# A change to a kernel

A Trainium2 kernel in Tile. Each change is traced through the code before it is run; then its result is given, and at the end why.

## The inputs

From the reference program:

~~~python
D_MODEL = 1024
BATCH = 1
SEQ = 256
DEPTH = 2
HEAD_DIM = 64
POOL_WIDTH = D_MODEL // 4
POOL_WINDOWS = (2, 4, 8, 16)
N_POOL_GROUPS = len(POOL_WINDOWS)
POOL_GROUP_DIM = POOL_WIDTH // N_POOL_GROUPS
CONV_WIDTH = (3 * D_MODEL) // 8
CONV_KERNEL = 31
SGU_WIDTH = D_MODEL - POOL_WIDTH - CONV_WIDTH
SGU_HEADS = SGU_WIDTH // HEAD_DIM
CHUNK = 128
D_MIX = POOL_WIDTH + CONV_WIDTH + SGU_WIDTH
D_IN = POOL_WIDTH + 2 * CONV_WIDTH + 2 * SGU_WIDTH
D_FF = ((8 * D_MODEL // 3 + 127) // 128) * 128
N_EXPERTS = 8
TOP_K = 2
D_FF_EXPERT = 7 * D_MODEL // 2
N_MOD = 6
EPS = 1e-6
CTX_LEN = 256
GRID_W = 64
HG_WIDTH = D_MODEL // 2
HG_DIM = 128
HG_HEADS = HG_WIDTH // HG_DIM
CHUNK_2 = 64
DA_WIDTH = D_MODEL // 4
DA_HEADS = 4
DA_V = DA_WIDTH // DA_HEADS
DA_QK = DA_V // 2
DA_QK_WIDTH = DA_HEADS * 2 * DA_QK
Q_BLOCK = 128
ROPE_THETA = 10000.0
ROPE_AXIS_DIM = DA_QK // 2
FT_WIDTH = D_MODEL // 4
FT_GROUPS = 4
MIX_WIDTH = HG_WIDTH + DA_WIDTH + FT_WIDTH
def setup_inputs(seed=0):
    out = dict(first_inputs(seed))
    for name, value in second_inputs(seed + 1).items():
        if name != "x":
            out[name + "_2"] = value
    return out
def setup_inputs(seed=0):
    import zlib
    import numpy as np
    out = dict(_drawn_inputs(seed))
    spreads = {}
    factors = {'conv_b': 5.903,
     'conv_ln_b': 4.011,
     'router_b': 4.011,
     'norm_g_2': 3.037,
     'hg_lb_logits_2': 8.0,
     'hg_onorm_2': 8.0,
     'da_subln_2': 8.0}
    for name, (base, spread) in spreads.items():
        noise = np.random.default_rng([zlib.crc32(name.encode()), seed]).standard_normal(out[name].shape)
        drawn = base * np.exp(spread * noise) if base else spread * noise
        out[name] = __import__('jax').numpy.asarray(drawn.astype(out[name].dtype))
    for name, factor in factors.items():
        out[name] = (out[name] * factor).astype(out[name].dtype)
    return out
~~~

## The kernel

This version passes the check below. Parts that the changes do not touch are left out, as marked.

~~~python
import math
from contextlib import ExitStack
import numpy as np
import concourse.bass as bass
import concourse.tile as tile
from concourse import mybir
F32 = mybir.dt.float32
F32R = mybir.dt.float32r
I32 = mybir.dt.int32
U8 = mybir.dt.uint8
AF = mybir.ActivationFunctionType
ALU = mybir.AluOpType
AX = mybir.AxisListType
P = 128
D = 1024
T = 256
DEPTH = 2
EPS = 1e-6
CONV_K = 31
HALO = CONV_K // 2
KO = [0, 1, 5, 6, 7, 2, 3, 4]
KO2 = [6, 7, 4, 5, 0, 1, 2, 3]
LEVELS = [64, 32, 16, 8, 4, 2, 1]
N_EXP = 8
LB_LAYER = 1
W_BUFS, H_BUFS, S_BUFS = (4, 4), (4, 3), (12, 21, 6, 8)
K_BUFS, G_BUFS, M_BUFS, A_BUFS, T_BUFS = (4, 3), (3, 3), (8, 5), (2, 2), (2, 1, 1)
PP_SPEC = []
for _l in range(2):
    PP_SPEC += [(f"gm{_l}", 8), (f"gf{_l}", 8), (f"psc{_l}", 2), (f"cw{_l}", 93), (f"cb{_l}", 3),
                (f"clg{_l}", 3), (f"clb{_l}", 3), (f"sb{_l}", 6), (f"g0_{_l}", 8), (f"g2_{_l}", 8),
                (f"ab{_l}", 32), (f"mb{_l}", 32)]
PP_SPEC += [("c", 8), ("c2", 16), ("rw", 64)]
PP_OFF = {}
_o = 0
for _n, _w in PP_SPEC:
    PP_OFF[_n] = (_o, _w)
    _o += _w
PP_W = _o
CC_SPEC = [("ident", 128), ("ones", 128), ("tri", 128), ("iota", 128), ("rev8", 8), ("psum", 3), ("pick1", 4), ("pick2", 8)]
CC_OFF = {}
_o = 0
for _n, _w in CC_SPEC:
    CC_OFF[_n] = (_o, _w)
    _o += _w
CC_W = _o
LATE = mybir.DependencyInfo(mybir.DependencyClass.Sync, mybir.DependencyReason.DATA)
class Mods:
    pass
class Res:
    def __init__(self, w, h, a, aw, e, sc, t, s, st, sa, sb, k, g, m):
        self.w, self.h, self.a, self.aw, self.e, self.sc, self.t = w, h, a, aw, e, sc, t
        self.s, self.st, self.sa, self.sb, self.k, self.g, self.m = s, st, sa, sb, k, g, m
        self.sl = st
        self.i = {}
    def turn(self, kind):
        pools = getattr(self, kind)
        i = self.i.get(kind, 0)
        self.i[kind] = i + 1
        return pools[i % len(pools)]
class Task:
    def __init__(self, b, gen, res, key):
        self.b, self.gen, self.res, self.key, self.at = b, gen, res, key, None
    def step(self, n=1):
        for _ in range(n):
            self.b.use(self.res, self.key)
            self.at = next(self.gen, "end")
        return self.at
    def run(self, label="end"):
        while self.at != label and self.step() != label:
            pass
class Builder:
    def __init__(self, tc, A, out, es, taps=None):
        self.tc, self.nc, self.A, self.out = tc, tc.nc, A, out
        self.taps = taps or {}
        E = es.enter_context
        def pool(name, bufs, **kw):
            return E(tc.tile_pool(name=name, bufs=bufs, **kw))
# ... lines 79 to 99 left out
        self.R = self.R0
# ... lines 101 to 104 left out
    def use(self, res, key):
        if self.key is not None:
            self.prio[self.key] = self.tc.cur_priority
        self.R, self.key = res, key
        self.tc.cur_priority = self.prio[key]
    def tile(self, pool, cols, dt=F32):
        self.n += 1
        return pool.tile([P, cols], dt, tag=pool.name, name=f"{pool.name}t{self.n}")
    @staticmethod
    def shaped(v, shape):
        v = v[:, :int(np.prod(shape))]
        if len(shape) == 2:
            v = v.rearrange("p (a b) -> p a b", a=shape[0])
        elif len(shape) == 3:
            v = v.rearrange("p (a b c) -> p a b c", a=shape[0], b=shape[1])
        return v
    def s2(self, *shape, dt=F32, pool=None):
        return self.shaped(self.tile(pool or self.R.s, 512, dt), shape)
    def st(self, *shape, dt=F32):
        return self.s2(*shape, dt=dt, pool=self.R.st)
    def sa(self, *shape, dt=F32):
        return self.s2(*shape, dt=dt, pool=self.R.sa)
    def sb(self, *shape, dt=F32):
        return self.s2(*shape, dt=dt, pool=self.R.sb)
    def k2(self, *shape):
        return self.s2(*shape, pool=self.R.k)
    def g1(self, w=256, dt=F32):
        return self.tile(self.R.g, 256, dt)[:, :w]
    def m1(self, w, dt=F32):
        return self.tile(self.R.m, 16, dt)[:, :w]
    def acc(self, *shape, kind="a"):
        return self.shaped(self.tile(self.R.turn(kind), 512), shape)
    def tp(self, *shape):
        return self.shaped(self.tile(self.R.turn("t"), 512), shape)
    ms = tp
    def dram(self, rows, cols=512):
        self.n += 1
        return self.dp.tile([rows, cols], F32, tag=f"dt{self.n}", name=f"dt{self.n}")
    def pp(self, name):
        o, w = PP_OFF[name]
        return self.ppt[:, o:o + w]
    def cc(self, name):
        o, w = CC_OFF[name]
        return self.cct[:, o:o + w]
    def tap(self, name, ap):
        if name in self.taps:
            self.nc.sync.dma_start(self.taps[name], ap)
    def tapx(self, name, xs):
        for t in range(2):
            for n in range(2):
                self.tap(f"{name}_{t}_{n}", xs[t][n])
    def wtile(self):
        return self.tile(self.R.turn("w"), 1024)
    def wload(self, dram):
        kt, n = dram.shape[1], dram.shape[2]
        v = self.wtile()[:, :kt * n].rearrange("p (k n) -> p k n", k=kt)
        self.nc.sync.dma_start(v, dram)
        return v
    def htile(self):
        return self.tile(self.R.turn("h"), 1024, F32R)
    def wparts(self, dram):
        kt, n = dram.shape[1], dram.shape[2]
        st = max(1, 1024 // n)
        for k0 in range(0, kt, st):
            ks = min(st, kt - k0)
            src = self.wload(dram[:, k0:k0 + ks])
            h, l = (self.shaped(self.htile(), (ks, n)) for _ in range(2))
            self.split(h, l, src)
            yield k0, ks, h, l
    def mm3(self, ps, lh, ll, rh, rl, first, last, start=None):
        mm = self.nc.tensor.matmul
        before = self.mark
        skip = start is not None
        i = mm(ps, lh, rh, start=start if skip else first, stop=False, skip_group_check=skip)
        if first:
            self.mark = i
            if start is False:
                self.tc.add_manual_dep(i.ins, before.ins.name, LATE, reason="order of the starts in a bank")
        mm(ps, lh, rl, start=False, stop=False, skip_group_check=skip)
        mm(ps, ll, rh, start=False, stop=last, skip_group_check=skip)
    def late(self, dma):
        self.tc.add_manual_dep(dma.ins, self.mark.ins.name, LATE, reason="buffers of loads that could go far ahead")
    def half_rsqrt(self, h, w):
        V = self.nc.vector
        j = self.m1(w, I32)
        V.tensor_scalar(j, h.bitcast(I32), -0.5, float(0x5F3759DF - 0x400000 - 2 ** 31), op0=ALU.mult, op1=ALU.add)
        y = j.bitcast(F32)
        for _ in range(3):
            t, z = self.m1(w), self.m1(w)
            V.tensor_tensor(t, y, y, op=ALU.mult)
            V.tensor_tensor(t, t, h, op=ALU.mult)
            V.scalar_tensor_tensor(z, t, 1.5, y, op0=ALU.subtract, op1=ALU.mult)
            y = z
        return y
    def rsqrt(self, x, w, n):
        h = self.m1(w)
        self.nc.vector.tensor_scalar(h, x, 0.5 / n, 0.5 * EPS, op0=ALU.mult, op1=ALU.add)
        return self.half_rsqrt(h, w)
    def sumsq(self, x, out):
        j = self.st(512)
        self.nc.scalar.activation(j, x, AF.Square, scale=math.sqrt(0.5 / D), accum_out=out)
    def rstd(self, ss):
        h = self.m1(2)
        self.nc.vector.scalar_tensor_tensor(h, ss[:, 0], 0.5 * EPS, ss[:, 1], op0=ALU.add, op1=ALU.add)
        return self.half_rsqrt(h, 2)
    def rstd_rows(self, xs):
        ss = self.m1(4).rearrange("p (n t) -> p n t", n=2)
        for t in range(2):
            for n in range(2):
                self.sumsq(xs[t][n], ss[:, n, t:t + 1])
        return self.rstd(ss)
    def split(self, out_h, out_l, src):
        self.nc.scalar.copy(out_h, src)
        self.nc.vector.tensor_sub(out_l, src, out_h)
    def xnorm(self, xs, pool=None):
        r = self.rstd_rows(xs)
        xn = [[None, None], [None, None]]
        for t in range(2):
            for n in range(2):
                y = self.s2(512, pool=pool or self.R.st)
                if n == 0:
                    self.nc.vector.tensor_scalar(y, xs[t][n], r[:, t:t + 1], None, op0=ALU.mult)
                else:
                    self.nc.scalar.activation(y, xs[t][n], AF.Copy, scale=r[:, t:t + 1])
                xn[t][n] = y
        return xn
    def affine_f32(self, ps, kp, Aff, Bff, pool=None):
        hf = self.s2(2, ps.shape[2], pool=pool or self.R.st)
        for q in range(2):
            k = 2 * kp + q
            if q == 0:
                self.nc.vector.tensor_scalar(hf[:, q], ps[:, q], Aff[:, k:k + 1], Bff[:, k:k + 1],
                                             op0=ALU.mult, op1=ALU.add)
            else:
                self.nc.scalar.activation(hf[:, q], ps[:, q], AF.Identity, scale=Aff[:, k:k + 1],
                                          bias=Bff[:, k:k + 1])
        return hf
    def affine_split(self, ps, kp, Aff, Bff, pool=None):
        hf = self.affine_f32(ps, kp, Aff, Bff)
        w = ps.shape[2]
        hh, hl = self.s2(2, w, dt=F32R, pool=pool), self.s2(2, w, dt=F32R, pool=pool)
        self.split(hh, hl, hf)
        return hh, hl
    def norm_affine(self, xs, Aff, Bff):
        xn = self.xnorm(xs)
        idn = self.cc("ident")
        H = []
# ... lines 252 to 260 left out
    def Hk(self, H, k, sl=slice(0, 256)):
        hh, hl = H[k // 2]
        return hh[:, k % 2, sl], hl[:, k % 2, sl]
    def conds(self):
        self.ct = self.cp.tile([P, 8, 32], F32, name="conds")
        self.nc.vector.memset(self.ct, 0.0)
        for name, o, n in (("c2", 0, 2), ("c", 2, 1)):
            self.nc.scalar.activation(self.ct[:, :, o:o + n], self.pp(name).rearrange("p (k c) -> p k c", k=8), AF.Silu)
    def new_mods(self, ncond, bias):
        m = Mods()
        m.nc = ncond
        m.psum = self.cc("psum")[:, 0:2] if ncond == 2 else self.cc("psum")[:, 2:3]
        m.pick = self.cc(f"pick{ncond}")
        m.bias = self.pp(bias).rearrange("p (a k) -> p a k", a=4)
        self.n += 1
        m.pp = self.cp.tile([P, 4, 8, ncond], F32, name=f"modpp{self.n}")
        m.gates = {}
        return m
    def gemv_step(self, m, c, A, name, l, grow):
        b, r = divmod(c, 6)
        if r < 4:
            self.shift_scale(m, b, r, A[f"{name}_s"][l, b, r])
        else:
            self.gate_row(m, b, r - 4, A[f"{name}_g"][l, b, r - 4], A[f"{name}_b"][l:l + 1], grow)
    def shift_scale(self, m, b, q, w_dram):
        nc, nr = self.nc, m.nc
        ps = self.acc(128)
# ... lines 288 to 301 left out
    def gate_row(self, m, b, half, w_dram, b_dram, grow):
        nc, nr = self.nc, m.nc
        V = nc.vector
        mi = 3 * b + 2
        ps = self.acc(512)
# ... lines 307 to 314 left out
        ps = self.tp(512)
# ... lines 316 to 326 left out
    def affine(self, m, which, i, gname):
        self.n += 1
        a = self.cp.tile([P, 8], F32, name=f"aff{self.n}")
        self.nc.vector.scalar_tensor_tensor(a, m.pp[:, 2 * which + 1, :, i], 1.0, self.pp(gname),
                                            op0=ALU.add, op1=ALU.mult)
        b = self.cp.tile([P, 8], F32, name=f"bff{self.n}")
        self.nc.vector.tensor_copy(b, m.pp[:, 2 * which, :, i])
        return a, b
    def proj(self, *a):
        for _ in self.proj_parts(*a):
            pass
    def proj_parts(self, H, w, n, evac, kind="a"):
        ps = [self.acc(n, kind=kind) for _ in range(2)]
        for pc in range(2):
            for k0, ks, h, l in self.wparts(w[:, pc * 4:pc * 4 + 4]):
                for t in range(2):
                    for j in range(ks):
                        k = pc * 4 + k0 + j
                        lh, ll = self.Hk(H, k, slice(t * 128, t * 128 + 128))
                        self.mm3(ps[t], lh, ll, h[:, j], l[:, j], k == 0, k == 7)
                yield
        for t in range(2):
            evac(t, ps[t])
    def glu_evac(self, ps, w=256):
        sg = self.g1()
        self.nc.scalar.activation(sg, ps[:, :256], AF.Silu)
        a = self.g1()
        self.nc.vector.tensor_mul(a, ps[:, 256:], sg)
        return a
    def ffn(self, H, gu, dn, nu, part, size=2):
        idn = self.cc("ident")
        act = {}
        secs = [range(u, min(nu, u + size)) for u in range(0, nu, size)]
        nsec = len(secs)
        def unit(u):
            ps = [self.acc(2, 256, kind="aw") for _ in range(2)]
            for pc in range(2):
                for k0, ks, h, l in self.wparts(gu[u][:, pc * 4:pc * 4 + 4]):
# ... lines 365 to 377 left out
        def down(si, n):
            sec = secs[si]
            ka, kb = 2 * sec[0], 2 * sec[-1] + 2
            ps = [self.acc(512, kind="aw") for _ in range(2)]
            for k1 in range(ka, kb, 4):
                for k0, ks, h, l in self.wparts(dn[n, :, k1:min(kb, k1 + 4)]):
# ... lines 384 to 398 left out
    def wout(self, M, w, korder, done):
# ... lines 400 to 407 left out
        for n in range(2):
            ps = [self.acc(512, kind="aw") for t in range(2)]
            for pc in range(2):
                for k0, ks, h, l in self.wparts(w[n, :, pc * 4:pc * 4 + 4]):
                    for t in range(2):
                        for j in range(ks):
                            i = pc * 4 + k0 + j
                            lh, ll = (x[:, t * 128:t * 128 + 128] for x in M[korder[i]])
                            self.mm3(ps[t], lh, ll, h[:, j], l[:, j], i == 0, i == 7)
            done(n, ps)
            yield
    def add_gated(self, xs, t, n, ps, G):
        V = self.nc.vector
        y = self.st(512)
        V.tensor_mul(y, ps, G)
        V.tensor_add(xs[t][n], y, xs[t][n])
    def mixer1(self, l, H, M):
        nc, A = self.nc, self.A
        V, S, idn = nc.vector, nc.scalar, self.cc("ident")
        mix = {}
        glu, gt = [], []
        for i in range(3):
            g = self.sa(288)
            nc.gpsimd.memset(g[:, 0:HALO], 0.0)
            nc.gpsimd.memset(g[:, HALO + T:2 * HALO + T], 0.0)
            gt.append(g)
        wa = A["win_a"][l]
        pool_a = []
        for i in range(4):
            ps = [self.acc(256) for _ in range(2)]
            for k0, ks, h, lw in self.wparts(wa[i]):
                for half in range(2):
                    for j in range(ks):
                        k = k0 + j
                        sl = slice(half * 128, half * 128 + 128)
                        if i < 3:
                            rh, rl = self.Hk(H, k)
                            self.mm3(ps[half], h[:, j, sl], lw[:, j, sl], rh, rl, k == 0, k == 7)
                        else:
                            lh, ll = self.Hk(H, k, sl)
                            self.mm3(ps[half], lh, ll, h[:, j], lw[:, j], k == 0, k == 7)
            if i < 3:
                sg = self.g1()
                S.activation(sg, ps[1], AF.Sigmoid)
                V.tensor_mul(gt[i][:, HALO:HALO + T], ps[0], sg)
            else:
                for t in range(2):
                    a = self.s2(256)
                    S.copy(a, ps[t])
                    pool_a.append(a)
            if i % 2:
                yield
            if i == 3:
                self.pooling(l, pool_a, mix)
        lng, lnb = self.k2(384), self.k2(384)
        nc.gpsimd.dma_start(lng, A["sgu_ln_g"][l:l + 1].to_broadcast([P, 384]))
        nc.gpsimd.dma_start(lnb, A["sgu_ln_b"][l:l + 1].to_broadcast([P, 384]))
        wb = A["win_b"][l]
        vln, us = [], []
        def v_evac(t, ps):
            st, mv = self.m1(6), self.m1(2)
            V.bn_stats(st, ps)
            V.bn_aggr(mv, st)
            r = self.rsqrt(mv[:, 1:2], 1, 1)
            x = self.s2(384)
            V.tensor_scalar(x, ps, mv[:, 0:1], r, op0=ALU.subtract, op1=ALU.mult)
            V.tensor_mul(x, x, lng)
            V.tensor_add(x, x, lnb)
            vln.append(x)
        def u_evac(t, ps):
            x = self.sa(384)
            S.copy(x, ps)
            us.append(x)
# ... lines 481 to 485 left out
        for j in range(2):
            nc.gpsimd.dma_start(sw[j], A["sgu_wT"][l, :, 3 * j:3 * j + 3])
        outc = []
        for t in range(2):
# ... lines 490 to 493 left out
            o = self.s2(384)
            sb = self.pp(f"sb{l}")
            for h in range(6):
                sl = slice(h * 64, h * 64 + 64)
                V.scalar_tensor_tensor(o[:, sl], pg[:, sl], sb[:, h:h + 1], us[t][:, sl], op0=ALU.add, op1=ALU.mult)
            outc.append(o)
        for c0, cn in ((0, 2), (2, 1)):
            ps = self.tp(cn, 256)
            for q in range(cn):
                for t in range(2):
                    nc.tensor.transpose(ps[:, q, t * 128:t * 128 + 128], outc[t][:, (c0 + q) * 128:(c0 + q + 1) * 128], idn)
            f = self.s2(cn, 256)
            S.copy(f, ps)
            for q in range(cn):
                mix[5 + c0 + q] = f
        yield
        cw, cb = self.pp(f"cw{l}"), self.pp(f"cb{l}")
        ys = []
        for i in range(3):
            y = self.g1()
            V.tensor_scalar(y, gt[i][:, 0:T], cw[:, i * 31:i * 31 + 1], cb[:, i:i + 1], op0=ALU.mult, op1=ALU.add)
            for j in range(1, CONV_K):
                V.scalar_tensor_tensor(y, gt[i][:, j:j + T], cw[:, i * 31 + j:i * 31 + j + 1], y,
                                       op0=ALU.mult, op1=ALU.add)
            ys.append(y)
        pt = [self.tp(384) for _ in range(2)]
        yn = []
        for t in range(2):
            for i in range(3):
                nc.tensor.transpose(pt[t][:, i * 128:i * 128 + 128], ys[i][:, t * 128:t * 128 + 128], idn)
            st, mv = self.m1(6), self.m1(2)
            V.bn_stats(st, pt[t])
            V.bn_aggr(mv, st)
            r = self.rsqrt(mv[:, 1:2], 1, 1)
            x = self.s2(384)
            V.tensor_scalar(x, pt[t], mv[:, 0:1], r, op0=ALU.subtract, op1=ALU.mult)
            yn.append(x)
        lg, lb = self.pp(f"clg{l}"), self.pp(f"clb{l}")
        for c0, cn in ((0, 2), (2, 1)):
            ps = self.tp(cn, 256)
            f = self.s2(cn, 256)
            for q in range(cn):
                i = c0 + q
                for t in range(2):
                    nc.tensor.transpose(ps[:, q, t * 128:t * 128 + 128], yn[t][:, i * 128:i * 128 + 128], idn)
                S.activation(f[:, q], ps[:, q], AF.Silu, bias=lb[:, i:i + 1], scale=lg[:, i:i + 1])
            ch, cl = self.s2(cn, 256, dt=F32R), self.s2(cn, 256, dt=F32R)
            self.split(ch, cl, f)
            for q in range(cn):
                mix[2 + c0 + q] = (ch[:, q], cl[:, q])
        M.update(mix)
        yield
    def pooling(self, l, pool_a, mix):
        nc, A = self.nc, self.A
        bands = [self.wload(A["bands"][:, t]) for t in range(2)]
        pw = self.k2(256)
        nc.gpsimd.dma_start(pw, A["pool_w"][l])
        psc = self.pp(f"psc{l}")
        o = self.s2(2, 256)
        for g2 in range(2):
            pd = self.tp(256)
            for gg in range(2):
                g = 2 * g2 + gg
                for t in range(2):
                    nc.tensor.matmul(pd[gg * 64:gg * 64 + 64], pool_a[t][:, g * 64:g * 64 + 64],
                                     bands[t][:, g], start=t == 0, stop=t == 1)
            df = self.g1()
            nc.scalar.copy(df, pd)
            po = self.tp(256)
            nc.tensor.matmul(po, pw[:, g2 * 128:g2 * 128 + 128], df, start=True, stop=True)
            nc.scalar.activation(o[:, g2], po, AF.Copy, scale=psc[:, g2:g2 + 1])
            mix[g2] = o
    def block1_mix(self, xs, m, l):
        a, b = self.affine(m, 0, 0, f"gm{l}")
        H = self.norm_affine(xs, a, b)
        self.M1 = M = {}
        yield
        yield from self.mixer1(l, H, M)
    def block1_out(self, xs, m, l):
        M = self.M1
        def done(n, ps):
            G = self.gate_bc(m, 2, 0, n)
            for t in range(2):
                self.add_gated(xs, t, n, ps[t], G)
        yield from self.wout(M, self.A["wout"][l], KO, done)
    def block1_ffn(self, xs, m):
        a, b = self.affine(m, 1, 0, "gf0")
        H = self.norm_affine(xs, a, b)
        yield
        G = [self.gate_bc(m, 5, 0, n) for n in range(2)]
        def part(si, nsec, t, n, ps):
            self.add_gated(xs, t, n, ps, G[n])
        yield from self.ffn(H, self.A["fgu"], self.A["fdn"], 11, part)
    def moe(self, xs, m):
        nc, A = self.nc, self.A
        Aff, Bff = self.affine(m, 1, 0, "gf1")
        V, S, idn, ones = nc.vector, nc.scalar, self.cc("ident"), self.cc("ones")
        xn = self.xnorm(xs, self.xpools[0])
        keep = []
        for kp in range(4):
# ... lines 594 to 599 left out
            keep.append(self.affine_f32(ps, kp, Aff, Bff, self.xpools[0]))
        rw = self.pp("rw").rearrange("p (k e) -> p k e", k=8)
        rb = self.m1(8)
        nc.gpsimd.dma_start(rb, A["router_b"][0:1].to_broadcast([P, 8]))
        lg = self.m1(16).rearrange("p (t e) -> p t e", t=2)
        for t in range(2):
# ... lines 606 to 609 left out
        def m28():
            return self.m1(16).rearrange("p (t e) -> p t e", t=2)
        def bc8(a):
            return a[:, :, None].to_broadcast([P, 2, 8])
        rev = self.cc("rev8")[:, None, :].to_broadcast([P, 2, 8])
        def top(v):
            mx = self.m1(2)
            V.tensor_reduce(mx, v, AX.X, ALU.max)
            c = m28()
            V.tensor_tensor(c, v, bc8(mx), op=ALU.is_ge)
            V.tensor_tensor(c, c, rev, op=ALU.mult)
            r = self.m1(2)
            V.tensor_reduce(r, c, AX.X, ALU.max)
            oh = m28()
            V.tensor_tensor(oh, rev, bc8(r), op=ALU.is_equal)
            return mx, oh
        m1_, oh1 = top(lg)
        l2 = m28()
        V.scalar_tensor_tensor(l2, oh1, -3.0e38, lg, op0=ALU.mult, op1=ALU.add)
        m2_, oh2 = top(l2)
        d = self.m1(2)
# ... lines 631 to 633 left out
        w1, w2 = self.m1(2), self.m1(2)
        V.tensor_scalar(w1, e2, 1.0, None, op0=ALU.add)
        V.reciprocal(w1, w1)
        V.tensor_mul(w2, e2, w1)
        cp = self.cp
        cw = cp.tile([P, 2, 8], F32, name="cw")
        sel = cp.tile([P, 2, 8], F32, name="sel")
        pos = cp.tile([P, 2, 8], F32, name="pos")
        t1 = m28()
        V.tensor_tensor(t1, oh1, bc8(w1), op=ALU.mult)
        V.tensor_tensor(cw, oh2, bc8(w2), op=ALU.mult)
        V.tensor_add(cw, cw, t1)
        V.tensor_add(sel, oh1, oh2)
        tri = self.cc("tri")
# ... lines 648 to 653 left out
        V.tensor_scalar(pos, pos, 1.0, None, op0=ALU.subtract)
        ps = self.ms(8)
# ... lines 656 to 659 left out
        cnt = cp.tile([P, 1], I32, name="cnt")
# ... lines 661 to 667 left out
        pos2 = cp.tile([P, 2, 8], F32, name="pos2")
        V.tensor_scalar(pos2, pos, 128.0, None, op0=ALU.subtract)
# ... lines 670 to 676 left out
        for n in range(2):
            G = self.gate_bc(m, 5, 0, n)
# ... lines 679 to 681 left out
    def overflow(self, xn, Aff, Bff, pos, cw, y):
        nc, A = self.nc, self.A
        V, S, idn, iota = nc.vector, nc.scalar, self.cc("ident"), self.cc("iota")
        for e in range(8):
# ... lines 686 to 690 left out
            Xh, Xl = (self.shaped(self.tile(self.R.turn("w"), 1024, F32R), (8, 128)) for _ in range(2))
# ... lines 692 to 729 left out
    def scatter(self, pn, ws, yh, yl, DT, y, n):
        nc = self.nc
        nc.scalar.activation(yh, pn, AF.Copy, scale=ws)
        nc.vector.scalar_tensor_tensor(yl, pn, ws, yh, op0=ALU.mult, op1=ALU.subtract)
        for t in range(2):
            ps = self.ms(512)
            nc.tensor.matmul(ps, DT(t), yh, start=True, stop=False)
            nc.tensor.matmul(ps, DT(t), yl, start=False, stop=True)
            nc.vector.tensor_add(y[t][n], ps, y[t][n])
    def experts(self, xn, Aff, Bff, pos, cw, y):
        nc, A = self.nc, self.A
        V, S, idn = nc.vector, nc.scalar, self.cc("ident")
        iota = self.cc("iota")
        def gather(pr):
# ... lines 744 to 748 left out
            X = []
# ... lines 750 to 761 left out
            DT = self.s2(2, 256, dt=F32R)
# ... lines 763 to 797 left out
            def down(p):
                if not pn:
                    pn.extend(self.acc(512, kind="aw") for _ in range(2))
                ah, al = act[p]
                for k1 in (0, 2):
                    for q, _, h, l in self.wparts(A["mdn"][e, :, 4 * p + k1:4 * p + k1 + 2]):
                        k = k1 + q
                        for n in range(2):
                            ns = slice(n * 512, n * 512 + 512)
                            self.mm3(pn[n], ah[:, k], al[:, k], h[:, 0, ns], l[:, 0, ns],
                                     p == 0 and k == 0, p == 6 and k == 3)
# ... lines 809 to 825 left out
    def setup(self):
        nc, A, cp = self.nc, self.A, self.cp
        self.ppt = cp.tile([P, PP_W], F32, name="ppt")
        nc.scalar.dma_start(self.ppt, A["ppk"])
        self.cct = cp.tile([P, CC_W], F32, name="cct")
        nc.scalar.dma_start(self.cct, A["ccst"])
        self.maskt = cp.tile([P, 7, P], U8, name="maskt")
        self.levt = cp.tile([P, 2, 9 * P], F32R, name="levt")
    def load_x(self, dram, late=False):
        xs = []
        for t in range(2):
            r = []
            for n in range(2):
                x = self.s2(512, pool=self.xp)
                i = self.nc.sync.dma_start(x, dram[t * 128:t * 128 + 128, n * 512:n * 512 + 512])
                if late:
                    self.late(i)
                r.append(x)
            xs.append(r)
        return xs
    def gemv_layer(self, *a):
        for c in range(12):
            self.gemv_step(a[0], c, *a[1:])
            yield
# ... lines 850 to 858 left out
        def task(gen, res, key="lead"):
            return Task(self, gen, res, key)
        def grow(l):
            def f(mi, half):
                i = 1 if mi == 2 else 3
                return A["norm_g"][l, i:i + 1, half * 512:half * 512 + 512]
            return f
# ... lines 866 to 873 left out
    def plan(self, xs, m, m2, sh, task, G0, G1, G2, G3):
        R0, R1, RM, RL = self.R0, self.R1, self.RM, self.RL
        def weave(t, *others, label="end"):
            while t.at != label and t.step() != label:
                for o, n in others:
                    o.step(n)
# ... lines 880 to 886 left out
        B = task(self.ctx_stream(m2, sh), R1, "fill")
# ... lines 888 to 913 left out
        C = task(self.ctx_keys(m2, sh), R1)
# ... lines 915 to 922 left out
    def first_end(self, xs):
        nc, V = self.nc, self.nc.vector
        r = self.rstd_rows(xs)
        for n in range(2):
            g = self.k2(512)
            nc.gpsimd.dma_start(g, self.A["final_g"][0:1, n * 512:n * 512 + 512].to_broadcast([P, 512]))
            for t in range(2):
                V.scalar_tensor_tensor(xs[t][n], xs[t][n], r[:, t:t + 1], g, op0=ALU.mult, op1=ALU.mult)
    def levels_setup(self):
        nc, A = self.nc, self.A
        w = self.wtile()[:, :7 * P].rearrange("p (a b) -> p a b", a=7)
        nc.sync.dma_start(w, A["masks"])
        nc.vector.tensor_copy(self.maskt, w)
        for d in range(2):
            for c in (slice(0, 5 * P), slice(5 * P, 9 * P)):
                w = self.wtile()[:, :c.stop - c.start]
                nc.sync.dma_start(w, A["levels"][:, d, c])
                nc.scalar.copy(self.levt[:, d, c], w)
    def ctx_stream(self, m2, sh):
        xc = self.load_x(self.A["ctx"])
        yield from self.stream2(xc, m2[0], 0, 1, sh[0], "ctx")
    def ctx_keys(self, m2, sh):
        a, b = self.affine(m2[1], 0, 1, "g0_1")
        H = self.norm_affine(self.xc, a, b)
        yield
        yield from self.mixer2(1, H, sh[1], None, "keys")
    def lat_stream(self, xs, m, l, sh):
        yield from self.stream2(xs, m, l, 0, sh, "lat")
    def gate_bc(self, m, mi, i, half):
        g = self.s2(512)
        self.late(self.nc.gpsimd.dma_start(g, m.gates[mi, half][i:i + 1].to_broadcast([P, 512])))
        return g
    def add_norm_gated(self, xs, yg, ss):
        r = self.rstd(ss)
        for t in range(2):
            for n in range(2):
                self.nc.vector.scalar_tensor_tensor(xs[t][n], yg[t][n], r[:, t:t + 1], xs[t][n], op0=ALU.mult, op1=ALU.add)
    def stream2(self, xs, m, l, i, shared, kind):
        A = self.A
        a, b = self.affine(m, 0, i, f"g0_{l}")
        H = self.norm_affine(xs, a, b)
        M = {}
# ... lines 965 to 970 left out
        def gated(t, n, y, G):
            self.sumsq(y, ss[:, n, t:t + 1])
            yg[t][n] = self.st(512)
            self.nc.vector.tensor_mul(yg[t][n], y, G)
        def done(n, ps):
            G = self.gate_bc(m, 2, i, n)
            for t in range(2):
                gated(t, n, ps[t], G)
            if n == 1:
                if kind == "ctx":
                    res[0] = self.xc = self.load_x(A["ctx"], late=True)
                self.add_norm_gated(res[0], yg, ss)
# ... lines 983 to 986 left out
        H = self.norm_affine(xs, a, b)
        ss = self.m1(4).rearrange("p (n t) -> p n t", n=2)
        ys = [[None, None], [None, None]]
        G = {}
        def part(si, nsec, t, n, ps):
            if si == 0:
                ys[t][n] = self.s2(512)
                self.nc.scalar.copy(ys[t][n], ps)
            else:
                self.nc.vector.tensor_add(ys[t][n], ps, ys[t][n])
            if si == nsec - 1:
                if t == 0:
                    G[n] = self.gate_bc(m, 5, i, n)
                gated(t, n, ys[t][n], G[n])
# ... lines 1001 to 1003 left out
    def transpose4(self, src, n, w=128):
        ps = self.tp(n, 128)
        for q in range(n):
            self.nc.tensor.transpose(ps[:w, q], src[:, q * w:q * w + w], self.cc("ident"))
        return ps
    def lower_bounds(self):
        nc = self.nc
        V, S = nc.vector, nc.scalar
# ... lines 1012 to 1015 left out
        V.tensor_tensor(mx, a0, a1, op=ALU.max)
# ... lines 1017 to 1027 left out
    def mixer2(self, l, H, sh, M, kind):
        nc, A = self.nc, self.A
        V, S, idn = nc.vector, nc.scalar, self.cc("ident")
# ... lines 1031 to 1035 left out
        def chunk(c, evac):
            self.proj(H, w2[c], 512, evac)
# ... lines 1038 to 1044 left out
        def rot(o, ps, t):
            if not lat:
                S.copy(o, ps)
                return
            cs, sn = rope[t][:, 0:256], rope[t][:, 256:512]
            b = self.g1()
            V.tensor_mul(o, ps, cs)
            pv, bv, sv = (x.rearrange("p (g b e) -> p g b e", b=2, e=8) for x in (ps, b, sn))
            for i in range(2):
                V.tensor_mul(bv[:, :, i], pv[:, :, 1 - i], sv[:, :, i])
            V.tensor_add(o, o, b)
        def ev0(t, ps):
            x = self.s2(512)
            rot(x[:, 0:256], ps[:, 0:256], t)
            S.copy(x[:, 256:512], ps[:, 256:512])
            dq.append(x[:, 0:256])
            us.append(x[:, 256:512])
        def ev1(t, ps):
            x = self.s2(512)
            rot(x[:, 0:256], ps[:, 0:256], t)
            S.copy(x[:, 256:512], ps[:, 256:512])
            dk.append(x[:, 0:256])
            dv.append(x[:, 256:512])
        qT, v, gn = [], [], []
        def ev_q(t, ps):
            x = self.st(512)
            S.activation(x, ps, AF.Silu)
            pq = self.transpose4(x, 4)
            y = self.s2(4, 128)
            S.copy(y, pq)
            qT.append(y)
        def ev_v(t, ps):
            x = self.s2(512)
            S.copy(x, ps)
            v.append(x)
        def ev_g(t, ps):
            if t == 0:
                on.append(self.k2(128))
                nc.gpsimd.dma_start(on[0], A["onorm"][l:l + 1].to_broadcast([P, 128]))
            x = self.s2(4, 128)
            S.activation(x, ps.rearrange("p (a b) -> p a b", a=4), AF.Silu)
            V.tensor_mul(x, x, on[0][:, None, :].to_broadcast([P, 4, 128]))
            gn.append(x)
# ... lines 1088 to 1122 left out
        KT = []
# ... lines 1124 to 1157 left out
        def attention():
            vals = keys()
            qd = self.sb(2, 256)
            for t in range(2):
                ps = self.transpose4(dq[t], 2)
                S.copy(qd[:, :, t * 128:t * 128 + 128], ps)
            del dq[:], dk[:]
            return self.diff_attn(l, qd, KT, vals, M, 512 if lat else 256, lam_init)
# ... lines 1166 to 1172 left out
            def dense():
                for c, ev in ((3, ev_v), (4, ev_g)):
                    yield from self.proj_parts(H, w2[c], 512, ev)
                self.fourier(us, M)
                yield
# ... lines 1178 to 1213 left out
    def pat(self, d, i, n=1):
        return self.levt[:, d, i * P:(i + n) * P]
# ... lines 1216 to 1224 left out
                nc.tensor.matmul(ps, self.cc("ones"), lf[near], start=False, stop=True)
# ... lines 1226 to 1229 left out
        ps = self.tp(4, 128)
# ... lines 1231 to 1238 left out
    def rec_levels(self, lf, qT, kT, lat):
        nc = self.nc
        V, S = nc.vector, nc.scalar
        Sd, Lx, Rx, edge = [None, None], [None, None], [None, None], [None, None]
        for t in range(2):
# ... lines 1244 to 1264 left out
            for g in range(2):
                i0 = 0 if g == 0 else 4 + t
                names = LEVELS[:4] if g == 0 else ([0] + LEVELS[4:] if t == 0 else LEVELS[4:] + [0])
                E = []
# ... lines 1269 to 1282 left out
                for li, hb in enumerate(names):
                    L, R = self.st(4, 128), self.st(4, 128)
# ... lines 1285 to 1291 left out
                    def half(x, b):
                        return x.rearrange("p a (n b h) -> p a n b h", b=2, h=hb)[:, :, :, b]
# ... lines 1294 to 1311 left out
    def rec_out(self, qT, v, gn, sh, M, lat, parts):
        nc = self.nc
        V, S = nc.vector, nc.scalar
# ... lines 1315 to 1356 left out
        yield
    def transposed(self, ys, p0):
        ps = self.tp(2, 256)
        for q in range(2):
            for t in range(2):
                y = ys[t]
                src = y[:, p0 + q] if len(y.shape) == 3 else y[:, (p0 + q) * 128:(p0 + q + 1) * 128]
                self.nc.tensor.transpose(ps[:, q, t * 128:t * 128 + 128], src, self.cc("ident"))
        return ps
    def fourier(self, us, M):
# ... lines 1367 to 1374 left out
        ys = []
# ... lines 1376 to 1384 left out
        for c in range(2):
            for i in range(2):
                nc.tensor.matmul(po[:, c], d64[:, i], ys[c][:, i], start=i == 0, stop=i == 1)
        o = self.s2(2, 256)
        nc.scalar.copy(o, po)
        M[6] = M[7] = o
    def diff_attn(self, l, qd, KT, vals, M, nk, lam_init):
        nc, A = self.nc, self.A
        V, S = nc.vector, nc.scalar
        sc = 32 ** -0.5
        lv = self.k2(128)
        nc.gpsimd.dma_start(lv, A["lam"][l:l + 1].to_broadcast([P, 128]))
        sn = self.k2(64)
        nc.gpsimd.dma_start(sn, A["subln"][l:l + 1].to_broadcast([P, 64]))
        pr = self.g1(64)
        for j in range(2):
            V.tensor_mul(pr[:, j * 32:j * 32 + 32], lv[:, j * 64:j * 64 + 32], lv[:, j * 64 + 32:j * 64 + 64])
        dots = self.m1(2)
        V.tensor_reduce(dots, pr.rearrange("p (a b) -> p a b", a=2), AX.X, ALU.add)
        S.activation(dots, dots, AF.Exp)
        lam = self.m1(1)
        V.tensor_sub(lam, dots[:, 0:1], dots[:, 1:2])
        V.tensor_scalar(lam, lam, lam_init, None, op0=ALU.add)
        V.tensor_scalar(sn, sn, 1.0 - lam_init, None, op0=ALU.mult)
        nkt = nk // 128
        ys = []
        for qt in range(2):
            y = self.g1()
            for h in range(4):
                ps_, sums = [], self.m1(2)
                for mm_ in range(2):
                    hm = h * 2 + mm_
                    g, pb = hm // 4, 32 * (hm % 4)
                    ps = self.acc(nk, kind="sc")
                    nc.tensor.matmul(ps, qd[pb:pb + 32, g, qt * 128:qt * 128 + 128],
                                     KT[g][pb:pb + 32, 0:nk], start=True, stop=True)
                    mx = self.m1(1)
                    V.tensor_reduce(mx, ps, AX.X, ALU.max)
                    V.tensor_scalar(mx, mx, -sc, None, op0=ALU.mult)
                    p = self.sa(nk)
                    S.activation(p, ps, AF.Exp, scale=sc, bias=mx, accum_out=sums[:, mm_:mm_ + 1])
                    ps_.append(p)
                r = self.m1(2)
                V.reciprocal(r, sums)
                V.tensor_mul(r[:, 1:2], r[:, 1:2], lam)
                V.tensor_scalar(ps_[1], ps_[1], r[:, 1:2], None, op0=ALU.mult)
                V.scalar_tensor_tensor(ps_[0], ps_[0], r[:, 0:1], ps_[1], op0=ALU.mult, op1=ALU.subtract)
                pw = self.transpose4(ps_[0], nkt)
                wT = self.sa(nkt, 128)
# ... lines 1434 to 1439 left out
                yield
            sq = self.g1()
            S.activation(sq, y, AF.Square)
            ss = self.m1(4)
            V.tensor_reduce(ss, sq.rearrange("p (a b) -> p a b", a=4), AX.X, ALU.add)
            r = self.rsqrt(ss, 4, 64)
            for h in range(4):
                hs = slice(h * 64, h * 64 + 64)
                V.scalar_tensor_tensor(y[:, hs], y[:, hs], r[:, h:h + 1], sn, op0=ALU.mult, op1=ALU.mult)
            ys.append(y)
        ps = self.transposed(ys, 0)
        o = self.s2(2, 256)
        S.copy(o, ps)
        M[4] = M[5] = o
        yield
def _kchunks(w, n):
    C = w.shape[1] // n
    return np.ascontiguousarray(w.reshape(8, P, C, n).transpose(2, 1, 0, 3))
def _level_patterns():
    s, t = np.arange(P)[:, None], np.arange(P)[None, :]
    f, b = [], []
    for h in LEVELS:
        m = (t // (2 * h)) * 2 * h + h
        right = t % (2 * h) >= h
        f.append(np.where(right, (s >= m) & (s <= t), (s > t) & (s < m)))
        b.append(np.where(right, (s >= m) & (s < t), (s >= t) & (s < m)))
    fx0, fx1 = s > t, s <= t
    bx0, bx1 = s >= t, s < t
    out = [f[0:4] + [fx0] + f[4:] + [fx1], b[0:4] + [bx0] + b[4:] + [bx1]]
    return np.ascontiguousarray(np.array(out, np.float32).transpose(2, 0, 1, 3).reshape(P, 2, 9 * P))
def _constants():
    c = {}
    cc = np.zeros((P, CC_W), np.float32)
    def put(name, a):
        o, w = CC_OFF[name]
        cc[:, o:o + w] = a
    put("ident", np.eye(P))
    put("ones", 1.0)
    put("tri", np.triu(np.ones((P, P)), 1))
    put("iota", np.arange(P)[None, :])
    put("rev8", 8 - np.arange(8)[None, :])
    e = np.eye(P).reshape(P, 4, 32)
    put("psum", e.sum(1)[:, :3])
    put("pick1", e[:, :, 2])
    put("pick2", e[:, :, :2].reshape(P, 8))
    c["ccst"] = cc
    c["levels"] = _level_patterns()
    masks = np.zeros((P, 7, P), np.float32)
    i = np.arange(P)
    for j, h in enumerate(LEVELS):
        masks[:, j] = (i[:, None] // (2 * h) == i // (2 * h)) & (i[:, None] // h != i // h)
    c["masks"] = masks
    tt = np.arange(T)
    ang = 2 * np.pi * (np.outer(tt, tt) % T) / T
    c["dft"] = np.ascontiguousarray(np.concatenate([np.cos(ang), np.sin(ang)], 1)).astype(np.float32)
    cc64 = np.arange(64)
    a64 = 2 * np.pi * (np.outer(cc64, cc64) % 64) / 64
    bd = np.zeros((P, 2, P))
    for o in (0, 64):
        bd[o:o + 64, 0, o:o + 64] = np.cos(a64) / 128.0
        bd[o:o + 64, 1, o:o + 64] = -np.sin(a64) / 128.0
    c["dft64"] = bd.astype(np.float32)
    inv = 1.0 / (np.float32(10000.0) ** (np.arange(0, 16, 2, dtype=np.float32) / np.float32(16)))
    rc = np.stack([tt // 64, tt % 64], -1).astype(np.float32)[:, :, None] * inv.astype(np.float32)
    cos, sin = np.cos(rc), np.sin(rc)
    ct = np.stack([cos, cos], 2).reshape(T, 32)
    st = np.stack([-sin, sin], 2).reshape(T, 32)
    c["rope"] = np.ascontiguousarray(np.concatenate([np.tile(ct, (1, 8)), np.tile(st, (1, 8))], 1)).astype(np.float32)
    bands = np.zeros((4, T, T))
    for g, w in enumerate((2, 4, 8, 16)):
        for t in range(T):
            lo, hi = max(0, t - w // 2), min(T, t + w // 2)
            bands[g, lo:hi, t] = 1.0 / (hi - lo)
            bands[g, t, t] -= 1.0
    c["bands"] = np.ascontiguousarray(bands.reshape(4, 2, P, T).transpose(2, 1, 0, 3)).astype(np.float32)
    return c
def _layouts(inp):
    a = {}
    f = {k: np.asarray(v) for k, v in inp.items()}
    a["x"] = np.ascontiguousarray(f["x"][0])
    ppk = np.zeros((P, PP_W), np.float32)
    def put(name, arr):
        o, w = PP_OFF[name]
        ppk[:, o:o + w] = arr
    def cols(v, k):
        return v.reshape(k, P).T
    for l in range(2):
        put(f"gm{l}", cols(f["mix_norm_g"][l], 8))
        put(f"gf{l}", cols(f["ffn_norm_g"][l], 8))
        put(f"psc{l}", cols(f["pool_scale"][l], 2))
        put(f"cw{l}", f["conv_w"][l].reshape(31, 3, P).transpose(2, 1, 0).reshape(P, 93))
        put(f"cb{l}", cols(f["conv_b"][l], 3))
        put(f"clg{l}", cols(f["conv_ln_g"][l], 3))
        put(f"clb{l}", cols(f["conv_ln_b"][l], 3))
        put(f"sb{l}", f["sgu_b"][l].T)
        put(f"g0_{l}", cols(f["norm_g_2"][l, 0], 8))
        put(f"g2_{l}", cols(f["norm_g_2"][l, 2], 8))
        shift_scale = [0, 1, 3, 4]
        put(f"ab{l}", cols(f["ada_b"][l].reshape(6, D)[shift_scale].reshape(-1), 32))
        put(f"mb{l}", cols(f["b_mod_2"][l].reshape(6, D)[shift_scale].reshape(-1), 32))
    put("c", cols(f["c"][0], 8))
    put("c2", np.stack([cols(f["c_2"][0], 8), cols(f["c_ctx_2"], 8)], -1).reshape(P, 16))
    put("rw", f["router_w"][0].reshape(8, P, 8).transpose(1, 0, 2).reshape(P, 64))
    a["ppk"] = ppk
    for name, w in (("ada", f["ada_w"]), ("mod", f["w_mod_2"])):
        w6 = w.reshape(2, 8, P, 2, 6, 4, P)
        a[f"{name}_s"] = np.ascontiguousarray(w6[:, :, :, :, :4].transpose(0, 3, 5, 2, 1, 4, 6)).reshape(2, 2, 4, P, 8, 512)
        wg = w6[:, :, :, :, 4:].reshape(2, 8, P, 2, 2, 2, 256)
        a[f"{name}_g"] = np.ascontiguousarray(wg.transpose(0, 3, 4, 5, 2, 1, 6))
    a["ada_b"] = f["ada_b"]
# ... lines 1550 to 1555 left out
    a["win_a"] = np.stack([_kchunks(wi[l][:, ca], 256) for l in range(2)])
    cb = list(range(1408, 1792)) + list(range(1024, 1408))
    a["win_b"] = np.stack([_kchunks(wi[l][:, cb], 384) for l in range(2)])
    wo = f["w_out"].reshape(2, 8, P, 2, 512)[:, KO]
    a["wout"] = np.ascontiguousarray(wo.transpose(0, 3, 2, 1, 4))
    a["sgu_ln_g"], a["sgu_ln_b"] = f["sgu_ln_g"], f["sgu_ln_b"]
    a["sgu_wT"] = np.ascontiguousarray(f["sgu_w"].transpose(0, 3, 1, 2))
    pw = np.zeros((2, P, 256), np.float32)
    for g in range(4):
        o = 64 * (g % 2)
        pw[:, o:o + 64, (g // 2) * 128 + o:(g // 2) * 128 + o + 64] = f["pool_w"][:, g]
    a["pool_w"] = pw
    def gu(wg, wu, n):
        return np.ascontiguousarray(np.concatenate([_kchunks(wg, 256), _kchunks(wu, 256)], axis=-1))
    def dn(wd):
        kt = wd.shape[0] // P
        return np.ascontiguousarray(wd.reshape(kt, P, 2, 512).transpose(2, 1, 0, 3))
    a["fgu"] = gu(f["ffn_w_gate"][0], f["ffn_w_up"][0], 11)
    a["fdn"] = dn(f["ffn_w_down"][0])
    a["mgu"] = np.stack([gu(f["moe_w_gate"][0, e], f["moe_w_up"][0, e], 14) for e in range(8)])
    a["mdn"] = np.ascontiguousarray(f["moe_w_down"][0].reshape(8, 28, P, D).transpose(0, 2, 1, 3))
    a["router_b"] = f["router_b"]
    a["final_g"] = f["final_norm_g"].reshape(1, D)
    a["ctx"] = np.ascontiguousarray(f["ctx_2"][0])
    a["mod_b"] = f["b_mod_2"]
# ... lines 1581 to 1584 left out
    a["win2"] = np.stack([_kchunks(w2[l][:, order], 512) for l in range(2)])
    wo2 = f["w_out_2"].reshape(2, 8, P, 2, 512)[:, KO2]
    a["wout2"] = np.ascontiguousarray(wo2.transpose(0, 3, 2, 1, 4))
    a["f2gu"] = np.stack([gu(f["w_ffn_in_2"][l][:, :2816], f["w_ffn_in_2"][l][:, 2816:], 11) for l in range(2)])
    a["f2dn"] = np.stack([dn(f["w_ffn_out_2"][l]) for l in range(2)])
    a["lbl"] = np.ascontiguousarray(f["hg_lb_logits_2"])
    a["onorm"] = f["hg_onorm_2"]
    a["lam"] = f["da_lambda_2"].reshape(2, 128)
    a["subln"] = f["da_subln_2"]
    a.update(_constants())
    return a
def _program(nc, shapes, taps=()):
    A = {}
    for name, (shape, dt) in shapes.items():
        A[name] = nc.dram_tensor(f"in_{name}_dram", shape, mybir.dt.from_np(dt), kind="ExternalInput").ap()
    out = nc.dram_tensor("out_0_dram", (T, D), F32, kind="ExternalOutput").ap()
    tp = {n: nc.dram_tensor(f"tap_{n}", s, F32, kind="ExternalOutput").ap() for n, s in taps}
    with tile.TileContext(nc, schedule_with_timeline_sim=True) as tc:
        with ExitStack() as es:
            b = Builder(tc, A, out, es, tp)
            b.build()
    return A
def kernel(**inputs):
    import concourse.bacc as bacc
    from concourse.bass_utils import run_bass_kernel_spmd as run
    a = _layouts(inputs)
    nc = bacc.Bacc("TRN2", target_bir_lowering=False, num_devices=1)
    _program(nc, {k: (v.shape, v.dtype) for k, v in a.items()})
    r = run(nc, [{f"in_{k}_dram": v for k, v in a.items()}], core_ids=[0])
    return r.results[0]["out_0_dram"].reshape(1, T, D)
~~~

## The check

Each version is built for the chip and then run in the instruction-level simulator with its race detector on. The run must end, and the outputs must be finite and agree with the reference within bounds. A version can fail by a data race, a semaphore race, a deadlock, NaN or inf, wrong values, a read of memory that it has not written, or a refusal by the build. The simulator fills memory that was never written with NaN and refuses most reads of bytes that still belong to an earlier tile. Tile gives a tile its slot at its first write; tiles of one tag take their slots in the order in which the code first writes them, while other ready work may be reordered; a deadlock over slots is found when the kernel is built.

## Change 1, to the kernel above

~~~diff
--- before.py
+++ after.py
@@ -27,7 +27,7 @@
 K_BUFS, G_BUFS, M_BUFS, A_BUFS, T_BUFS = (4, 3), (3, 3), (8, 5), (2, 2), (2, 1, 1)
 PP_SPEC = []
 for _l in range(2):
-    PP_SPEC += [(f"gm{_l}", 8), (f"gf{_l}", 8), (f"psc{_l}", 2), (f"cw{_l}", 93), (f"cb{_l}", 3),
+    PP_SPEC += [(f"gm{_l}", 8), (f"gf{_l}", 8), (f"psc{_l}", 2), (f"cw{_l}", 96), (f"cb{_l}", 3),
                 (f"clg{_l}", 3), (f"clb{_l}", 3), (f"sb{_l}", 6), (f"g0_{_l}", 8), (f"g2_{_l}", 8),
                 (f"ab{_l}", 32), (f"mb{_l}", 32)]
 PP_SPEC += [("c", 8), ("c2", 16), ("rw", 64)]
@@ -37,7 +37,7 @@
     PP_OFF[_n] = (_o, _w)
     _o += _w
 PP_W = _o
-CC_SPEC = [("ident", 128), ("ones", 128), ("tri", 128), ("iota", 128), ("rev8", 8), ("psum", 3), ("pick1", 4), ("pick2", 8)]
+CC_SPEC = [("ident", 128), ("ones", 128), ("tri", 128), ("iota", 128), ("rev8", 8), ("psum", 32), ("pick1", 4), ("pick2", 8)]
 CC_OFF = {}
 _o = 0
 for _n, _w in CC_SPEC:
@@ -425,7 +425,8 @@
         nc, A = self.nc, self.A
         V, S, idn = nc.vector, nc.scalar, self.cc("ident")
         mix = {}
-        glu, gt = [], []
+        gt = []
+        glu = self.dram(384, 288)
         for i in range(3):
             g = self.sa(288)
             nc.gpsimd.memset(g[:, 0:HALO], 0.0)
@@ -450,6 +451,7 @@
                 sg = self.g1()
                 S.activation(sg, ps[1], AF.Sigmoid)
                 V.tensor_mul(gt[i][:, HALO:HALO + T], ps[0], sg)
+                nc.gpsimd.dma_start(glu[i * 128:i * 128 + 128], gt[i])
             else:
                 for t in range(2):
                     a = self.s2(256)
@@ -507,15 +509,7 @@
             for q in range(cn):
                 mix[5 + c0 + q] = f
         yield
-        cw, cb = self.pp(f"cw{l}"), self.pp(f"cb{l}")
-        ys = []
-        for i in range(3):
-            y = self.g1()
-            V.tensor_scalar(y, gt[i][:, 0:T], cw[:, i * 31:i * 31 + 1], cb[:, i:i + 1], op0=ALU.mult, op1=ALU.add)
-            for j in range(1, CONV_K):
-                V.scalar_tensor_tensor(y, gt[i][:, j:j + T], cw[:, i * 31 + j:i * 31 + j + 1], y,
-                                       op0=ALU.mult, op1=ALU.add)
-            ys.append(y)
+        ys = self.conv(l, glu)
         pt = [self.tp(384) for _ in range(2)]
         yn = []
         for t in range(2):
@@ -543,6 +537,32 @@
                 mix[2 + c0 + q] = (ch[:, q], cl[:, q])
         M.update(mix)
         yield
+    def conv(self, l, glu):
+        nc = self.nc
+        cw = self.pp(f"cw{l}").rearrange("p (q s) -> p q s", q=12)
+        cb = self.pp(f"cb{l}")
+        eye = self.cc("psum")[:, None, :].to_broadcast([P, 24, 32])
+        pa, pb = self.acc(2, 256), self.acc(256)
+        ps = [pa[:, 0], pa[:, 1], pb]
+        for q0 in range(0, 12, 3):
+            dg = self.tile(self.R.turn("h"), 1024)[:, :768].rearrange("p (a m) -> p a m", a=24)
+            f = cw[:, q0:q0 + 3].rearrange("p q s -> p (q s)")
+            nc.gpsimd.tensor_tensor(dg, eye, f[:, :, None].to_broadcast([P, 24, 32]), op=ALU.mult)
+            x = self.wtile()[:, :3 * (T + 7)].rearrange("p (q t) -> p q t", q=3)
+            for r in range(4):
+                nc.sync.dma_start(x[32 * r:32 * r + 32], glu[32 * q0:32 * q0 + 96, 8 * r:8 * r + T + 7]
+                                  .rearrange("(q c) t -> c q t", q=3))
+            for t in range(8):
+                for q in range(3):
+                    i, j = divmod(q0 + q, 4)
+                    nc.tensor.matmul(ps[i][32 * j:32 * j + 32], dg[:, 8 * q + t], x[:, q, t:t + T],
+                                     start=t == 0, stop=t == 7)
+        ys = []
+        for i in range(3):
+            y = self.g1()
+            nc.scalar.activation(y, ps[i], AF.Identity, bias=cb[:, i:i + 1])
+            ys.append(y)
+        return ys
     def pooling(self, l, pool_a, mix):
         nc, A = self.nc, self.A
         bands = [self.wload(A["bands"][:, t]) for t in range(2)]
@@ -1479,7 +1499,7 @@
     put("iota", np.arange(P)[None, :])
     put("rev8", 8 - np.arange(8)[None, :])
     e = np.eye(P).reshape(P, 4, 32)
-    put("psum", e.sum(1)[:, :3])
+    put("psum", e.sum(1))
     put("pick1", e[:, :, 2])
     put("pick2", e[:, :, :2].reshape(P, 8))
     c["ccst"] = cc
@@ -1527,7 +1547,8 @@
         put(f"gm{l}", cols(f["mix_norm_g"][l], 8))
         put(f"gf{l}", cols(f["ffn_norm_g"][l], 8))
         put(f"psc{l}", cols(f["pool_scale"][l], 2))
-        put(f"cw{l}", f["conv_w"][l].reshape(31, 3, P).transpose(2, 1, 0).reshape(P, 93))
+        taps = np.concatenate([f["conv_w"][l], np.zeros((1, 384), np.float32)]).reshape(4, 8, 12, 32)
+        put(f"cw{l}", taps.transpose(0, 3, 2, 1).reshape(P, 96))
         put(f"cb{l}", cols(f["conv_b"][l], 3))
         put(f"clg{l}", cols(f["conv_ln_g"][l], 3))
         put(f"clb{l}", cols(f["conv_ln_b"][l], 3))
~~~

### Trace

1. The hunks in order.
 - `PP_SPEC`: `cw0` and `cw1` grow from 93 to 96 columns, so `ppt` grows by 6 fp32.
 - `CC_SPEC`: `psum` grows from 3 to 32 columns, so `cct` grows by 29 fp32.
 - `mixer1` start: the list `glu` becomes a DRAM tile [384, 288].
 - GLU branch: a gpsimd DMA stores each `gt[i]` into `glu`.
 - Conv: the Vector loop is replaced by `self.conv(l, glu)`.
 - New `conv`: pools a, h, w and g, matmuls into two PSUM tiles, loads from DRAM.
 - `_constants`: `psum` now receives all 32 columns.
 - `_layouts`: the taps are padded to 32 and permuted.

2. Constants. `e.sum(1)` over `np.eye(P).reshape(P, 4, 32)` gives row p a one at column p % 32, shape (128, 32), which fits the new width. `new_mods` reads columns 0:2 or 2:3, and these hold the same values as before. Later offsets come from `CC_OFF`, built by the same loop. The two tiles' data grow by 35 × 4 = 140 bytes per partition; the total cannot be formed from the printed lines.

3. Are the taps ordered as `conv` reads them? (32, 384) reshaped to (4, 8, 12, 32) puts tap k = 8r + s and channel 32q + c at [r, s, q, c]. The transpose (0, 3, 2, 1) gives [r, c, q, s], so partition 32r + c and column 8q + s. `conv` views `"p (q s) -> p q s", q=12`, with s = 8. These agree. Tap 31 (r = 3, s = 7) has weight 0. The concatenation needs `conv_w[l]` to be two-dimensional (31, 384). Its drawing is not printed, and the old reshape to (31, 3, 128) confirms only the element count.

4. The diagonal operand. For q0 = 0, `dg` is 24 × 32 = 768 of 1024 columns. `f` is 24 contiguous columns of `cw`. `dg[32r+c, 8q+s, m]` = weight × (c == m). Everything is in SBUF and fp32; the Trainium skill lists tensor_tensor as a GpSimd operation and bars that engine from PSUM. `ppt` and `cct` are loaded in `setup`. This operand is legal.

5. The moving operand. `x` takes 3 × 263 = 789 of 1024 columns. For r = 0 partitions 0:32 get `glu` columns 0:263; for r = 3 partitions 96:128 get columns 24:287. The rows are 32·q0 to 32·q0 + 95, split as (q c), so q selects 32 channels; at q0 = 9 the rows are 288:384, in range. Each DMA's SBUF side steps partitions only in dim 0. The four DMAs cover all 128 partitions of the view. The matmul reads `x[:, q, t:t + T]`; at t = 7 this is columns 7:263, inside the view.

6. Does the product match the convolution? Output time τ sums w[8r + t] · glu[τ + 8r + t], equal to the old `gt[i][:, j:j + T]` with j = 8r + t for j up to 30. At j = 31 the weight is 0, but the multiplication still takes place, on `glu` columns 31:287. The old loop stopped at j = 30, whose slice ended at 286. So column 286 is a new operand, and its writer has to be found.

7. PSUM groups. `pa` holds i = 0 and i = 1 in one bank, `pb` holds i = 2. At q0 = 0 the open groups are (i, j) = (0,0), (0,1), (0,2), in three quadrants. At q0 = 3 they are (0,3), (1,0), (1,1). The start of (1,0) clears quadrant 0 of the bank of `pa`, yet group (0,0) closed at its t = 7, and the Trainium skill's page on PSUM says a start clears the bits and not the data. At q0 = 6: (1,2), (1,3), (2,0); at q0 = 9: (2,1), (2,2), (2,3). No two open groups share a bank and quadrant. Output starts 0, 32, 64 and 96 are legal column tiles, and N = 256 fits a bank.

8. Slots. `conv` takes two `a` tiles, the number each projection in the loop above also takes at once, then one `h` and one `w` tile per trip, all consumed by that trip's matmuls. Three `g` tiles hold `ys`, as before. No tile waits on one written later. The bias read `cb[:, i:i + 1]` is a [P, 1] fp32 operand, legal for the activation.

9. Ordering through DRAM. `glu` is a pool tile, so its three writes and its loads are tracked by the framework as tile accesses; the writes come first in code. The store reads `gt[i]` after `V.tensor_mul`, again a tracked dependency. No semaphore is written by hand.

10. Who writes the bytes which the new store reads? `g = self.sa(288)` is a view of columns 0:288 of a [P, 512] tile. HALO = 31 // 2 = 15 and T = 256. The writes are:
 - `memset(g[:, 0:HALO])`: columns 0:15.
 - `memset(g[:, HALO + T:2 * HALO + T])`: columns 271:286.
 - `V.tensor_mul(gt[i][:, HALO:HALO + T], ...)`: columns 15:271.
 
 Together they cover 0:286. The store `nc.gpsimd.dma_start(glu[i * 128:i * 128 + 128], gt[i])` carries all 288 columns. Columns 286 and 287 have no writer in this tile.

11. Could an omitted line fill them? The section from `self.sa(288)` to the store at i = 0 is printed in full: memsets, matmuls, sigmoid, multiply, store. Nothing touches 286:288. On a fresh slot these bytes hold the simulator's NaN; on a reused slot they belong to an earlier tile, whose read is refused. Column 287 is never loaded back, but column 286 is, at r = 3.

12. Does the zero weight save the value? Past the store, 0 × NaN is NaN, and would reach output time 255 of every channel. That consequence comes later than the store.

13. Ranking. The layout, groups and slots hold as printed. The unwritten two columns are read on every schedule, first at the store of `gt[0]` in the first layer. The forecast is a read of memory that this tile never wrote, with NaN propagation as the alternative form in which the same fault might be reported.

Verdict before the run: it reads memory that it has not written, or goes out of bounds (chance of passing: 4 in 100).

### Result

The version read memory that it had not written, or went out of bounds.

~~~text
RuntimeError: Attempt to read data for sbuf tensor s2t788_3363 (id: 593) accessed memory that's partially uninitialized
~~~

## Trying a fix

Steps 10 and 13 found this fault: the partially uninitialized tile `s2t788_3363` is, by its pool, likely a `gt[i]`, whose columns 286 and 287 the new store reads unwritten. The second `memset` must reach 288; that also supplies the zero operand at column 286.

~~~diff
--- before.py
+++ after.py
@@ -431,5 +431,5 @@
             g = self.sa(288)
             nc.gpsimd.memset(g[:, 0:HALO], 0.0)
-            nc.gpsimd.memset(g[:, HALO + T:2 * HALO + T], 0.0)
+            nc.gpsimd.memset(g[:, HALO + T:288], 0.0)
             gt.append(g)
         wa = A["win_a"][l]
~~~

The writers now cover 0:15, 15:271 and 271:288, so the store reads only written bytes and tap 31 multiplies 0 by 0. No tile, slot or byte is added. The first run stopped at this read, so a later fault could still show: the partition-quarter loads, the quadrant groups in one PSUM bank, or the fp32 products. Steps 3 to 9 hold for these as printed, which makes a pass likely. Chance of passing: 90 in 100.

The patched version passed the check.

The pass confirms the patch in the simulator; the patched version was not run on a chip. It cures the fault and gives up nothing: the same memset writes two more columns per tile. "tap 31 multiplies 0 by 0" holds only at output times 240 to 255, where column 31 + τ of `glu` lies in the zeroed columns from 271 to 286; at earlier times tap 31 multiplies a value of the gated product by 0. "must reach 288" holds while the store stays full width and nothing else writes columns 286 and 287 before it. Matching the message to `gt[i]` was a guess at left-out pool names; the pass bears it out, since the patch adds writes to `gt[i]` alone.

## Why change 1 failed

The rule comes from the stated check: a store's read of SBUF bytes that were never written fails, whatever weight they meet later. Before the change the last tap's slice `gt[i][:, j:j + T]`, with j = 30, ended at 286, where the second memset also ended, so the two spare columns of the 288 had no reader.

On a chip (not run), column 286 would hold whatever SBUF held there. A finite leftover times 0 adds nothing; a NaN or infinity, by ordinary float arithmetic, would spoil output time 255.

The trace in hindsight. The forecast was right. Step 10 decided it by setting the columns written against the columns stored. Step 6 had already found column 286 as a new operand, since the slice at j = 31 ends at 287. Step 11 closed the escape through left-out lines, because the section is printed.

Step 11 left two forms open, NaN on a fresh slot or a refused read on a reused one; the message reports a refused read, "partially uninitialized", and names no earlier tile. The patched version, which differs only in the memset, bears out the conclusions of steps 3 to 9 in the simulator. Step 3 rested on the unseen shape of `conv_w[l]`, and step 9 on the framework's tracking of the DRAM tile.

To carry over. When a change replaces sliced reads of a padded tile by a copy of the whole tile, add up the column ranges of all its writers against the width that the copy reads, and check padded taps too, since a zero weight still reads its operand.
